# A change to a kernel

A Trainium2 kernel in raw Bass for eight cores. Each change is traced through the code before it is run; then its result is given, and at the end why.

## The inputs

From the reference program:

~~~python
D_MODEL = 2048
BATCH = 1
SEQ = 512
DEPTH = 1
CHUNK = 64
ATTN_WINDOW = 128
WINDOW_CHUNKS = ATTN_WINDOW // CHUNK
HEAD_DIM = 64
N_Q_HEADS = D_MODEL // (2 * HEAD_DIM)
N_KV_HEADS = 2
Q_PER_KV = N_Q_HEADS // N_KV_HEADS
ATTN_WIDTH = N_Q_HEADS * HEAD_DIM
KV_WIDTH = N_KV_HEADS * HEAD_DIM
POOL_WINDOWS = (2, 4, 8, 16)
POOL_WIDTH = D_MODEL // 2
N_POOL_GROUPS = len(POOL_WINDOWS)
POOL_GROUP = POOL_WIDTH // N_POOL_GROUPS
IN_WIDTH = ATTN_WIDTH + 2 * KV_WIDTH + POOL_WIDTH + 2 * D_MODEL
PEER_HEADS = 8
N_KEYS = 128
N_EXPERTS = N_KEYS * N_KEYS
PEER_QUERY_DIM = 256
PEER_HALF = PEER_QUERY_DIM // 2
PEER_TOPK = 16
PEER_TOKEN_BLOCK = 128
N_MOD = 6
RMS_EPS = 1e-6
kernel_name = "chunk_causal_hybrid_swa_pool_peer_block"
_drawn_inputs = setup_inputs
def setup_inputs(seed: int = 0) -> dict:
    key = jax.random.key(seed)
    ks = jax.random.split(key, 20)
    f32 = jnp.float32
    L, D = DEPTH, D_MODEL
    def nrm(k, shape, scale):
        return jax.random.normal(k, shape, f32) * scale
    return {
        "x": nrm(ks[0], (BATCH, SEQ, D), 1.0),
        "c": nrm(ks[1], (BATCH, D), 1.0),
        "w_ada": nrm(ks[2], (L, D, N_MOD * D), 0.5 * D ** -0.5),
        "b_ada": nrm(ks[3], (L, N_MOD * D), 0.01),
        "norm1_g": 1.0 + nrm(ks[4], (L, D), 0.05),
        "w_in": nrm(ks[5], (L, D, IN_WIDTH), D ** -0.5),
        "q_norm_g": 1.0 + nrm(ks[6], (L, HEAD_DIM), 0.05),
        "k_norm_g": 1.0 + nrm(ks[7], (L, HEAD_DIM), 0.05),
        "attn_sinks": nrm(ks[8], (L, N_Q_HEADS), 1.0),
        "pool_group_w": nrm(ks[9], (L, N_POOL_GROUPS, POOL_GROUP, POOL_GROUP), POOL_GROUP ** -0.5),
        "pool_scale": 1.0 + nrm(ks[10], (L, POOL_WIDTH), 0.1),
        "w_branch_attn": nrm(ks[11], (L, ATTN_WIDTH, D), ATTN_WIDTH ** -0.5),
        "w_branch_pool": nrm(ks[12], (L, POOL_WIDTH, D), POOL_WIDTH ** -0.5),
        "w_out": nrm(ks[13], (L, D, D), D ** -0.5),
        "norm2_g": 1.0 + nrm(ks[14], (L, D), 0.05),
        "w_query": nrm(ks[15], (L, D, PEER_HEADS * PEER_QUERY_DIM), D ** -0.5),
        "sub_keys": nrm(ks[16], (L, PEER_HEADS, 2, N_KEYS, PEER_HALF), PEER_HALF ** -0.5),
        "expert_down": nrm(ks[17], (L, N_EXPERTS, D), D ** -0.5),
        "expert_up": nrm(ks[18], (L, N_EXPERTS, D), (PEER_HEADS * PEER_TOPK) ** -0.5),
    }
def setup_inputs(seed=0):
    import zlib
    import numpy as np
    out = dict(_drawn_inputs(seed))
    spreads = {}
    factors = {'b_ada': 8.0,
     'norm1_g': 6.721,
     'q_norm_g': 8.0,
     'k_norm_g': 8.0,
     'attn_sinks': 8.0,
     'pool_scale': 3.853,
     'norm2_g': 8.0,
     'w_query': 3.842,
     'sub_keys': 3.865,
     'expert_down': 4.283,
     'expert_up': 3.845}
    for name, (base, spread) in spreads.items():
        noise = np.random.default_rng([zlib.crc32(name.encode()), seed]).standard_normal(out[name].shape)
        drawn = base * np.exp(spread * noise) if base else spread * noise
        out[name] = __import__('jax').numpy.asarray(drawn.astype(out[name].dtype))
    for name, factor in factors.items():
        out[name] = (out[name] * factor).astype(out[name].dtype)
    return out
~~~

## The kernel

This version passes the check below. Parts that the changes do not touch are left out, as marked.

~~~python
from contextlib import ExitStack
import numpy as np
import concourse.bass as bass
from concourse import mybir
F32 = mybir.dt.float32
U32 = mybir.dt.uint32
ALU = mybir.AluOpType
ACT = mybir.ActivationFunctionType
AX = mybir.AxisListType
P = 128
CORES = 8
D = 2048
C = D // P
T = 64
HD = 64
NQ, NKV = 16, 2
NH = NQ // NKV
AW, PW = NQ * HD, D // 2
WINDOWS = (2, 4, 8, 16)
NG = len(WINDOWS)
PG = PW // NG
PH, NK, TOPK = 8, 128, 16
PICKS = PH * TOPK // 2
HALF = D // 2
BANK = 512
EPS = 1e-6
SCALE = HD ** -0.5
MASKED = -1.0e30
NEG = -3.0e38
N_EXPERTS = NK * NK
SMALLEST_NORMAL = 2.0 ** -126
TILE = 2048
GROUPS = [("shift1_0", 8), ("shift1_1", 8), ("scale1_0", 8), ("scale1_1", 8),
          ("kv", 2), ("q", 8), ("pool", 8), ("ga_0", 8), ("ga_1", 8), ("gp_0", 8), ("gp_1", 8),
          ("wba_0", 4), ("wba_1", 4), ("wbp_0", 4), ("wbp_1", 4),
          ("gate1_0", 8), ("gate1_1", 8), ("out_0", 8), ("out_1", 8),
          ("shift2_0", 8), ("shift2_1", 8), ("scale2_0", 8), ("scale2_1", 8),
          ("query_0", 8), ("query_1", 8), ("gate2_0", 8), ("gate2_1", 8)]
FIRST, END, COUNT = {}, {}, dict(GROUPS)
# ... lines 40 to 43 left out
N_TILES = _n
RING = 12
PER = 4
PICK_GROUPS = PICKS // PER
SLOTS = TOPK // 2
def heads_of(g):
    first = g // 8 * 4 + g % 2 * 2
    return slice(first, first + 2)
def slots_of(g):
    first = g % 8 // 2
    return slice(first, SLOTS - first, SLOTS - 1 - 2 * first)
def column(n):
    g, head, slot = n // PER, n % PER // 2, n % 2
    slots = slots_of(g)
    return (heads_of(g).start + head) * SLOTS + slots.start + slot * slots.step
LEAD = 3
GATHERS = [("down", n) for n in range(PER * LEAD)]
for _g in range(PICK_GROUPS):
    GATHERS += [("up", PER * _g + n) for n in range(PER)]
    if _g + LEAD < PICK_GROUPS:
        GATHERS += [("down", PER * (_g + LEAD) + n) for n in range(PER)]
LEFT = [n % RING for n in range(N_TILES - RING, N_TILES)]
HOMES = 7
DOWN_RING, UP_RING = HOMES + 4, RING - 4
FINAL = [(0, 0, BANK), (1, 0, BANK // 2), (1, BANK // 2, BANK)]
VEC = [("c", C), ("b_shift1", C), ("b_scale1", C), ("b_shift2", C), ("b_scale2", C), ("g1", C), ("g2", C),
       ("pool_scale", PW // P), ("sinks", NH), ("q_g", HD), ("k_g", HD), ("mask", P), ("window", NG * T),
       ("ident", P), ("token", T), ("same_token", P), ("iota", TOPK), ("eps", 1)]
VCOL, _n = {}, 0
for _name, _w in VEC:
    VCOL[_name] = slice(_n, _n + _w)
    _n += _w
VEC_W = _n
def build(nc, stream, vec_in, gate_in, x_rows, pool_w, keys_t, down, up, out):
    ctx = ExitStack()
    with ctx:
        def sem(name):
            return ctx.enter_context(nc.semaphore(name))
        BASE, LIMIT, KB = 16512, 229368, 1024
        def at(name, shape, off, dt=F32):
            size = 4
            for n in shape[1:]:
                size *= n
            assert BASE + off + size <= LIMIT, (name, off, size)
            return nc.alloc_sbuf_tensor_at(name, shape, dt, offset=BASE + off)
        vec = at("vec", [P, VEC_W], 0)
        o = 4 * KB
        assert 4 * VEC_W <= o
        gate_rows = at("gate_rows", [2 * 4, 2 * BANK], o)
        small = at("small", [P, 640], o + 4 * KB)
        cond_rep = at("cond_rep", [P, C, T], o + 6 * KB + 512)
        home_mod = at("home_mod", [P, D], o + 10 * KB + 512)
        mod_row = [at(f"mod_row{k}", [P, 2, BANK], o + (10 + 4 * k) * KB + 512) for k in range(2)]
        o += 18 * KB + 512
        h_t = at("h_t", [P, C, P], o)
        h2_t = at("h2_t", [P, C, P], o)
        x1 = at("x1", [P, HALF], o + 8 * KB)
        gate = at("gate", [P, 2, BANK], o + 12 * KB)
        merged = at("merged", [P, HALF], o + 16 * KB)
        xn2 = at("xn2", [P, HALF], o + 16 * KB)
        m_t = at("m_t", [P, HALF // P, P], o + 20 * KB)
        x2_t = at("x2_t", [P, HALF // P, P], o + 20 * KB)
        sq2 = at("sq2", [P, HALF], o + 20 * KB)
        home_xn2 = at("home_xn2", [P, D], o + 16 * KB)
        home_h2t = at("home_h2t", [P, D], o)
        home_keys = at("home_keys", [P, D], o + 24 * KB)
        keys = at("keys", [P, 2 * PH, NK], o + 24 * KB)
        o += 32 * KB
        xr = at("xr", [P, D], o)
# ... lines 113 to 116 left out
        sc = at("sc", [P, 2, NH // 2, P], o + 22 * KB)
        p_t = at("p_t", [P, NH, P], o + 26 * KB)
        zp = at("zp", [P, PW], o + 30 * KB)
        pooled_t = at("pooled_t", [P, PW // P, T], o + 34 * KB)
        y_t = at("y_t", [P, AW // P, T], o + 36 * KB)
        yp_t = at("yp_t", [P, PW // P, T], o + 38 * KB)
        ga = at("ga", [P, 2, BANK], o + 40 * KB)
        gp = at("gp", [P, 2, BANK], o + 44 * KB)
        k_sq = at("k_sq", [P, NKV, HD], o + 48 * KB)
        kn = at("kn", [P, NKV, HD], o + 48 * KB + 512)
        v_rows = at("v_rows", [P, NKV * HD], o + 49 * KB)
        k_dup = at("k_dup", [P, NKV, 2, HD], o + 49 * KB + 512)
        k_t = at("k_t", [P, NKV, P], o + 50 * KB + 512)
        home_xr = at("home_xr", [P, D], o)
        home_query = at("home_query", [P, D], o + 8 * KB)
        q_rows = [at(f"q_rows{b}", [P, BANK], o + (8 + 2 * b) * KB) for b in range(2)]
        qr_t = [at(f"qr_t{b}", [P, 4, P], o + (12 + 2 * b) * KB) for b in range(2)]
        s_all = [at(f"s_all{b}", [P, 4, NK], o + (16 + 2 * b) * KB) for b in range(2)]
        s_rest = at("s_rest", [P, 4, NK], o + 20 * KB)
        cand = at("cand", [P, 2, TOPK, TOPK], o + 22 * KB)
        cand_rest = at("cand_rest", [P, 2, TOPK, TOPK], o + 24 * KB)
        pick = at("pick", [P, 4, TOPK, TOPK], o + 26 * KB)
        picked = at("picked", [P, 4, TOPK, TOPK], o + 30 * KB)
        val = at("val", [P, 4, TOPK], o + 34 * KB)
        val_at = at("val_at", [P, 4, TOPK], o + 34 * KB + 256, U32)
        val_at_f = at("val_at_f", [P, 4, TOPK], o + 34 * KB + 512)
        pos = at("pos", [P, 2, TOPK], o + 34 * KB + 768, U32)
        pos_ab = at("pos_ab", [P, 2, 2, TOPK], o + 35 * KB, U32)
        pos_f = at("pos_f", [P, 2, 2, TOPK], o + 35 * KB + 256)
        key_ij = at("key_ij", [P, 2, 2, TOPK], o + 35 * KB + 512)
        expert_f = at("expert_f", [P, 2 * 4, SLOTS], o + 41 * KB)
        no_row = at("no_row", [P, 4, SLOTS], o + 37 * KB + 640)
        down_f = at("down_f", [P, 4, SLOTS], o + 35 * KB + 768)
        up_rows = at("up_rows", [P, PICKS], o + 41 * KB + 256, U32)
        no_up = at("no_up", [P, PER], o + 41 * KB + 512)
        up_f = at("up_f", [P, PER], o + 41 * KB + 576)
        expert = at("expert", [P, PICKS], o + 36 * KB, U32)
        top = at("top", [P, 4, TOPK], o + 36 * KB + 256)
        weight = at("weight", [P, 4, TOPK], o + 36 * KB + 512)
        pick_weight = at("pick_weight", [P, 2 * 4, SLOTS], o + 41 * KB + 640)
        dots = at("dots", [P, PICKS], o + 36 * KB + 768)
        gelus = at("gelus", [P, PICKS], o + 37 * KB)
        acts = at("acts", [P, PICKS], o + 37 * KB + 256)
        products = [at("products_a", [P, D], o + 16 * KB), at("products_b", [P, D], o + 24 * KB)]
        home_last = at("home_last", [P, D], o + 42 * KB)
        DIAGS = 3
        diag = [at(f"diag{d}", [P, PER, T], o + (38 + d) * KB) for d in range(DIAGS)]
        o += 51 * KB + 512
        slot_pair = [at(f"slot_pair{s}", [P, 2 * TILE], o + 16 * KB * s) for s in range(RING // 2)]
        slot = [slot_pair[s // 2][:, s % 2 * TILE:(s % 2 + 1) * TILE] for s in range(RING)]
        homes = [home_xr, home_mod, home_xn2, home_last, home_h2t, home_keys, home_query]
        down_row = homes + [slot[s] for s in LEFT[:4]]
        up_row = [slot[s] for s in LEFT[4:]]
        def v(name):
            return vec[:, VCOL[name]]
        cursor = [0]
        def vector(width):
            cursor[0] += width
            assert cursor[0] <= 640
            return small[:, cursor[0] - width:cursor[0]]
        cond, c_sig = vector(C), vector(C)
        ss1, root1, rstd1 = vector(1), vector(1), vector(1)
        shift = [vector(C), vector(C)]
        scale = [vector(C), vector(C)]
        mul = [vector(C), vector(C)]
        k_ss, k_root, k_rstd = vector(NKV), vector(NKV), vector(NKV)
        q_ss, q_root, q_rstd = vector(NH), vector(NH), vector(NH)
        s_max, s_top, sink_d, sink_e, s_sum, s_den, s_inv = (vector(NH) for _ in range(7))
        ss2, root2, rstd2 = vector(1), vector(1), vector(1)
        w_sum, w_inv = vector(4), vector(4)
        low_banks = [ctx.enter_context(nc.psum_tensor(f"bank{b}", [P, BANK], F32)) for b in range(4)]
        h2_rows = ctx.enter_context(nc.psum_tensor("h2_rows", [P, 4 * BANK], F32))
        bank = [*low_banks, *(h2_rows[:, b * BANK:(b + 1) * BANK] for b in range(4))]
        def blocks(b, n):
            return bank[b][:, :].rearrange("p (n t) -> p n t", n=n)
# ... lines 192 to 194 left out
        x_taken, x1_loaded = sem("x_taken"), sem("x1_loaded")
        pair_landed = [sem(f"pair_landed{s}") for s in range(RING // 2)]
        tile_used = sem("tile_used")
        c_sig_ready, cond_ready = sem("c_sig_ready"), sem("cond_ready")
        ss1_ready, root1_ready, xn_ready = sem("ss1_ready"), sem("root1_ready"), sem("xn_ready")
# ... lines 200 to 213 left out
        av_done, y_ready = sem("av_done"), sem("y_ready")
        zp_ready, pooled_done, pooled_ready = sem("zp_ready"), sem("pooled_done"), sem("pooled_ready")
        linear_done, yp_ready = sem("linear_done"), sem("yp_ready")
        ga_ready, gp_ready = sem("ga_ready"), sem("gp_ready")
        wba_read, wbp_read, merged_ready = sem("wba_read"), sem("wbp_read"), sem("merged_ready")
        mt_done, mt_copied = sem("mt_done"), sem("mt_copied")
        gate1_ready, gate2_ready = sem("gate1_ready"), sem("gate2_ready")
        out_read, x1_ready = sem("out_read"), sem("x1_ready")
        ss2_ready, ss2_summed, root2_ready, xn2_ready = (sem("ss2_ready"), sem("ss2_summed"), sem("root2_ready"),
                                                         sem("xn2_ready"))
        x2t_done, x2t_copied = sem("x2t_done"), sem("x2t_copied")
        h2_even, h2_odd = sem("h2_even"), sem("h2_odd")
        h2r_done = sem("h2r_done")
        qr_copied, qrt_done, qrt_copied = sem("qr_copied"), sem("qrt_done"), sem("qrt_copied")
        sub_done, sub_copied = sem("sub_done"), sem("sub_copied")
        experts_ready, top_ready, top_exp = sem("experts_ready"), sem("top_ready"), sem("top_exp")
        down_landed = [sem(f"down_landed{s}") for s in range(DOWN_RING)]
        up_landed = [sem(f"up_landed{s}") for s in range(UP_RING)]
        acts_ready = sem("acts_ready")
        dots_done, gelu_done, diag_ready, ups_done = (sem("dots_done"), sem("gelu_done"), sem("diag_ready"),
                                                      sem("ups_done"))
        sum_done, ups_chosen = sem("sum_done"), sem("ups_chosen")
        final_ready, out_stored = sem("final_ready"), sem("out_stored")
        dve_step = sem("dve_step")
        def block_of(cc):
            return cc // 8 * 4 + cc % 4, cc // 4 % 2
        with nc.Block() as block:
            @block.sync
            def _(sp):
                def tiles(a, b):
                    for n in range(a, b, 2):
                        if n >= RING:
                            sp.wait_ge(tile_used, n - RING + 2)
                        sp.dma_start(slot_pair[n % RING // 2][:, :], stream[n // 2])\
                          .then_inc(pair_landed[n % RING // 2], 16)
                sp.dma_start(vec[:, :], vec_in).then_inc(vec_landed, 16)
                tiles(0, 2)
                sp.dma_start(xr[:, :], x_rows).then_inc(x_landed, 16)
                tiles(2, END["scale1_0"])
                sp.dma_start(pool_wt[:, :, :, :], pool_w).then_inc(pool_w_landed, 16)
                tiles(END["scale1_0"], END["wbp_1"])
                sp.dma_start(gate_rows[:, :], gate_in).then_inc(gate_landed, 16)
                tiles(END["wbp_1"], END["out_1"])
                sp.dma_start(keys[:, :, :], keys_t).then_inc(keys_landed, 16)
                tiles(END["out_1"], N_TILES)
                for n, (g, a, z) in enumerate(FINAL):
                    cols = slice(g * BANK + a, g * BANK + z)
                    sp.wait_ge(final_ready, n + 1)
                    sp.dma_start(out[:, cols], x1[:, cols]).then_inc(out_stored, 16)
                sp.wait_ge(out_stored, 16 * len(FINAL))
            @block.gpsimd
            def _(pool):
                for kind, n in GATHERS:
                    if kind == "down":
                        s = n % DOWN_RING
                        if n % (PICKS // 2) == 0:
                            pool.wait_ge(experts_ready, n // (PICKS // 2) + 1)
                        if n >= DOWN_RING:
                            pool.wait_ge(dots_done, n - DOWN_RING + 1)
                        elif n >= HOMES:
                            pool.wait_ge(tile_used, N_TILES - RING + n - HOMES + 1)
                        elif homes[n] is home_mod:
                            pool.wait_ge(cols_done, 4)
                        elif homes[n] is home_h2t:
                            pool.wait_ge(h2r_done, 1)
                        elif homes[n] is home_keys:
                            pool.wait_ge(sub_done, 2)
                        pool.indirect_dma_start(
                            down_row[s][:, :], None, down,
                            bass.IndirectOffsetOnAxis(ap=expert[:, column(n):column(n) + 1], axis=0),
                            bounds_check=N_EXPERTS - 1, oob_is_err=False).then_inc(down_landed[s], 16)
                    else:
                        s = n % UP_RING
                        if n % PER == 0:
                            pool.wait_ge(ups_chosen, n // PER + 1)
                        if n >= UP_RING:
                            pool.wait_ge(ups_done, n - UP_RING + 1)
                        else:
                            pool.wait_ge(tile_used, N_TILES - UP_RING + n + 1)
                        pool.indirect_dma_start(
                            up_row[s][:, :], None, up,
                            bass.IndirectOffsetOnAxis(ap=up_rows[:, n:n + 1], axis=0),
                            bounds_check=N_EXPERTS - 1, oob_is_err=False).then_inc(up_landed[s], 16)
            @block.tensor
            def _(pe):
                def product(name, b, lhs, t0=0, t1=None, opened=False):
                    count = COUNT[name]
                    for t in range(t0, count if t1 is None else t1):
                        n = FIRST[name] + t
                        pe.wait_ge(pair_landed[n % RING // 2], 16 * (n // RING + 1))
                        w = slot[n % RING].rearrange("p (c h n) -> p c h n", c=2, h=2)
                        for c in range(2):
                            cc = 2 * t + c
                            for h in range(2):
                                mm = pe.matmul(bank[b][h * T:(h + 1) * T, :], lhs(cc), w[:, c, h, :],
                                               start=(cc == 0 and not opened), stop=(cc == 2 * count - 1))
                        mm.then_inc(tile_used, 1)
                def cond_lhs(cc):
                    return cond_rep[:, cc, :]
                def gate_bias(b, row):
                    for h in range(2):
                        r = row + h
                        pe.matmul(bank[b][h * T:(h + 1) * T, :],
                                  gate_rows[:, BANK + r * T:BANK + (r + 1) * T], gate_rows[:, 0:BANK],
                                  start=True, stop=False)
                def mod_columns(k, b0):
                    for g in range(2):
                        for n in range(4):
                            mm = pe.transpose(bank[b0 + g][:, n * P:(n + 1) * P],
                                              mod_row[k][:, g, n * P:(n + 1) * P], ident)
                    mm.then_inc(cols_done, 1)
# ... lines 325 to 327 left out
                for g in range(2):
                    for h in range(2):
                        mm = pe.matmul(bank[2 + g][h * T:(h + 1) * T, :], ident[:, T:2 * T],
                                       xr[:, g * HALF + h * BANK:g * HALF + (h + 1) * BANK], start=True, stop=True)
                    mm.then_inc(x_taken, 1)
                product("shift1_0", 0, cond_lhs, t0=4)
# ... lines 334 to 349 left out
                for t in range(COUNT["kv"]):
                    n = FIRST["kv"] + t
                    pe.wait_ge(pair_landed[n % RING // 2], 16 * (n // RING + 1))
                    w = slot[n % RING].rearrange("p (c n) -> p c n", c=C // 2)
                    for c in range(C // 2):
                        cc = t * C // 2 + c
                        pe.wait_ge(*((h_odd, cc // 2 + 1) if cc % 2 else (h_even, cc // 2 + 1)))
                        mm = pe.matmul(bank[0][:, 0:2 * NKV * HD], h_t[:, cc, :], w[:, c, :],
                                       start=(cc == 0), stop=(cc == C - 1))
                    mm.then_inc(tile_used, 1)
                def h_own(cc):
                    return h_t[:, cc, T:2 * T]
                product("q", 1, h_own)
                for t in range(COUNT["pool"]):
                    n = FIRST["pool"] + t
                    pe.wait_ge(pair_landed[n % RING // 2], 16 * (n // RING + 1))
                    w = slot[n % RING].rearrange("p (c h n) -> p c h n", c=2, h=2)
                    for c in range(2):
                        cc = 2 * t + c
                        for h in range(2):
                            mm = pe.matmul(bank[2 + h][:, :], h_t[:, cc, :], w[:, c, h, :],
                                           start=(cc == 0), stop=(cc == C - 1))
                    mm.then_inc(tile_used, 1)
                pe.wait_ge(k_ready, 2)
                pe.wait_ge(cols_read, 1)
# ... lines 375 to 450 left out
                def half_columns(t):
                    def lhs(cc):
                        n, h = block_of(cc)
                        return t[:, n, h * T:(h + 1) * T]
                    return lhs
# ... lines 456 to 479 left out
                def h2_own(cc):
                    return h2_t[:, cc, 0:T]
                for cc in range(C):
                    pe.wait_ge(*((h2_odd, cc // 2 + 1) if cc % 2 else (h2_even, cc // 2 + 1)))
                    if cc % 2:
                        product("query_0", 0, h2_own, t0=cc // 2, t1=cc // 2 + 1)
                pe.wait_ge(cols_read, 4)
                def query_columns(b):
                    pe.wait_ge(qr_copied, b + 1)
                    for j in range(4):
                        mm = pe.transpose(bank[4 + 2 * b][:, j * P:(j + 1) * P],
                                          q_rows[b][:, j * P:(j + 1) * P], ident)
                    mm.then_inc(qrt_done, 1)
                def sub_scores(b):
                    pe.wait_ge(qrt_copied, b + 1)
                    for j in range(4):
                        for h in range(2):
                            head = 4 * b + 2 * h + j // 2
                            mm = pe.matmul(bank[5 + 2 * b][h * T:(h + 1) * T, j * NK:(j + 1) * NK],
                                           qr_t[b][:, j, h * T:(h + 1) * T], keys[:, 2 * head + j % 2, :],
                                           start=True, stop=True)
                    mm.then_inc(sub_done, 1)
# ... lines 502 to 521 left out
                def weighted_sum(n, g, rows):
                    for h in range(2):
                        mm = pe.matmul(bank[g][h * T:(h + 1) * T, :], diag[n // PER % DIAGS][:, n % PER, :],
                                       rows[:, h * BANK:(h + 1) * BANK], start=(n == 0), stop=(n == PICKS - 1))
                    return mm
                for n in range(PICKS):
                    s = n % UP_RING
                    if n % PER == 0:
                        pe.wait_ge(diag_ready, n + PER)
                    pe.wait_ge(up_landed[s], 16 * (n // UP_RING + 1))
                    left = weighted_sum(n, 0, up_row[s][:, 0:HALF])
                    right = weighted_sum(n, 1, up_row[s][:, HALF:D])
# ... lines 534 to 538 left out
            def _(act):
                act.wait_ge(vec_landed, 16)
                act.activation(c_sig, v("c"), ACT.Sigmoid).then_inc(c_sig_ready, 1)
                for g in range(2):
                    act.wait_ge(x_taken, g + 1)
                    act.activation(x1[:, g * BANK:(g + 1) * BANK], bank[2 + g][:, :], ACT.Copy).then_inc(x1_loaded, 1)
                act.wait_ge(ss1_ready, 1)
                act.activation(root1, ss1, ACT.Sqrt, bias=v("eps"), scale=1.0 / D).then_inc(root1_ready, 1)
# ... lines 547 to 549 left out
                def mod_rows(k, name, b0):
                    for g in range(2):
                        act.wait_ge(tile_used, END[f"{name}_{g}"])
                        act.activation(mod_row[k][:, g, :], bank[b0 + g][:, :], ACT.Copy).then_inc(rows_copied, 1)
                mod_rows(0, "shift1", 0)
# ... lines 555 to 557 left out
                for cc in range(1, C, 2):
                    act.activation(h_t[:, cc, :], h_t[:, cc, :], ACT.Identity, bias=shift[0][:, cc:cc + 1],
                                   scale=mul[0][:, cc:cc + 1]).then_inc(h_odd, 1)
                act.wait_ge(tile_used, END["kv"])
                act.activation(k_sq[:, :, :].rearrange("p a d -> p (a d)"), bank[0][:, 0:NKV * HD],
                               ACT.Square).then_inc(k_sq_ready, 1)
                act.activation(v_rows[:, :], bank[0][:, NKV * HD:2 * NKV * HD], ACT.Copy).then_inc(v_ready, 1)
                act.wait_ge(k_ss_ready, 1)
                act.activation(k_root, k_ss, ACT.Sqrt, bias=v("eps"), scale=1.0 / HD).then_inc(k_root_ready, 1)
                act.wait_ge(tile_used, END["q"])
                act.activation(q_sq[:, :, :].rearrange("p a d -> p (a d)"), bank[1][:, :],
                               ACT.Square).then_inc(q_sq_ready, 1)
                act.wait_ge(q_ss_ready, 1)
                act.activation(q_root, q_ss, ACT.Sqrt, bias=v("eps"), scale=1.0 / HD).then_inc(q_root_ready, 1)
                act.wait_ge(tile_used, END["pool"])
                for h in range(2):
                    act.activation(zp[:, h * BANK:(h + 1) * BANK], bank[2 + h][:, :], ACT.Copy).then_inc(zp_ready, 1)
                act.wait_ge(kt_done, 1)
                act.activation(k_t[:, :, :].rearrange("p a k -> p (a k)"), bank[4][:, 0:NKV * P],
# ... lines 577 to 589 left out
                for g in range(2):
                    act.wait_ge(tile_used, END[f"ga_{g}"])
                    act.activation(ga[:, g, :], bank[g][:, :], ACT.Sigmoid).then_inc(ga_ready, 1)
                act.wait_ge(av_done, 1)
                act.activation(y_t[:, :, :], blocks(7, AW // P), ACT.Copy).then_inc(y_ready, 1)
                for g in range(2):
                    act.wait_ge(tile_used, END[f"gp_{g}"])
                    act.activation(gp[:, g, :], bank[2 + g][:, :], ACT.Sigmoid).then_inc(gp_ready, 1)
                for g in range(2):
                    act.wait_ge(tile_used, END[f"gate1_{g}"])
                    act.activation(gate[:, g, :], bank[g][:, :], ACT.Copy).then_inc(gate1_ready, 1)
                for g in range(2):
# ... lines 602 to 619 left out
                def query_rows(b):
                    act.wait_ge(tile_used, END[f"query_{b}"])
                    act.activation(q_rows[b][:, :], bank[b][:, :], ACT.Copy).then_inc(qr_copied, 1)
                def query_scores(b):
                    act.wait_ge(qrt_done, b + 1)
                    act.activation(qr_t[b][:, :, :], blocks(4 + 2 * b, 4), ACT.Copy).then_inc(qrt_copied, 1)
                    act.wait_ge(sub_done, b + 1)
                    act.activation(s_all[b][:, :, :], blocks(5 + 2 * b, 4), ACT.Copy).then_inc(sub_copied, 1)
                query_rows(0)
                def top_weights(b):
                    act.wait_ge(top_ready, b + 1)
                    w = weight[:, 2 * b:2 * b + 2, :]
                    act.activation(w, w, ACT.Exp).then_inc(top_exp, 1)
# ... lines 633 to 637 left out
                for k in range(PICK_GROUPS):
                    act.wait_ge(dots_done, PER * (k + 1))
                    act.activation(gelus[:, PER * k:PER * (k + 1)], dots[:, PER * k:PER * (k + 1)],
                                   ACT.Gelu).then_inc(gelu_done, 1)
                    act.wait_ge(acts_ready, k + 1)
                    if k >= DIAGS:
                        act.wait_ge(ups_done, PER * (k - DIAGS + 1))
# ... lines 645 to 647 left out
                    if k == DIAGS:
                        for g in range(2):
                            act.wait_ge(tile_used, END[f"gate2_{g}"])
                            act.activation(gate[:, g, :], bank[2 + g][:, :], ACT.Copy).then_inc(gate2_ready, 1)
            @block.vector
            def _(dve):
                steps = [0]
                def step(ins):
                    steps[0] += 1
                    ins.then_inc(dve_step, 1)
                    dve.wait_ge(dve_step, steps[0])
                dve.wait_ge(c_sig_ready, 1)
                step(dve.tensor_tensor(cond, v("c"), c_sig, ALU.mult))
                dve.tensor_copy(cond_rep[:, :, :], cond.unsqueeze(2).to_broadcast([P, C, T])).then_inc(cond_ready, 1)
                dve.wait_ge(x_landed, 16)
                dve.tensor_tensor_reduce(h_t[:, :, :].rearrange("p c t -> p (c t)"), xr[:, :], xr[:, :], 1.0, 0.0,
# ... lines 664 to 668 left out
                def from_banks(dst, b0, bias, done):
                    dve.wait_ge(cols_done, done)
                    for g in range(2):
                        ins = dve.tensor_tensor(
                            dst[:, 8 * g:8 * g + 8].rearrange("p (h n) -> p n h", h=2),
                            blocks(b0 + g, 4)[:, :, 0:P:T],
                            bias[:, 8 * g:8 * g + 8].rearrange("p (h n) -> p n h", h=2), ALU.add)
                    return ins
                def modulation(k, shift_bank, scale_bank):
                    from_banks(shift[k], shift_bank, v(f"b_shift{k + 1}"), 2 * k + 1).then_inc(cols_read, 1)
                    from_banks(scale[k], scale_bank, v(f"b_scale{k + 1}"), 2 * k + 2).then_inc(cols_read, 1)
                    dve.wait_ge(cols_read, 2 * k + 2)
                    dve.scalar_tensor_tensor(out=mul[k], in0=scale[k], scalar=1.0, in1=v(f"g{k + 1}"),
                                             op0=ALU.add, op1=ALU.mult).then_inc(mod_ready, 1)
                    dve.wait_ge(mod_ready, k + 1)
# ... lines 684 to 692 left out
                dve.tensor_tensor(kn[:, :, :], bank[0][:, 0:NKV * HD].rearrange("p (a d) -> p a d", a=NKV),
                                  k_rstd.unsqueeze(2).to_broadcast([P, NKV, HD]), ALU.mult).then_inc(k_read, 1)
                dve.wait_ge(k_read, 1)
                for a in range(2):
                    dve.tensor_tensor(k_dup[:, :, a, :], kn[:, :, :],
                                      v("k_g").unsqueeze(1).to_broadcast([P, NKV, HD]), ALU.mult).then_inc(k_ready, 1)
                dve.wait_ge(q_sq_ready, 1)
                dve.tensor_reduce(q_ss, q_sq[:, :, :], AX.X, ALU.add).then_inc(q_ss_ready, 1)
# ... lines 701 to 708 left out
                def per_head(x):
                    return x.unsqueeze(2).to_broadcast([P, NH, P])
# ... lines 711 to 730 left out
                def merged_g(g):
                    return merged[:, g * BANK:(g + 1) * BANK]
                dve.wait_ge(ga_ready, 2)
                for g in range(2):
                    dve.wait_ge(tile_used, END[f"wba_{g}"])
                    dve.tensor_tensor(merged_g(g), ga[:, g, :], bank[g][:, :], ALU.mult).then_inc(wba_read, 1)
                dve.wait_ge(gp_ready, 2)
                for g in range(2):
                    dve.wait_ge(tile_used, END[f"wbp_{g}"])
                    dve.tensor_tensor(gp[:, g, :], gp[:, g, :], bank[2 + g][:, :], ALU.mult).then_inc(wbp_read, 1)
                dve.wait_ge(wba_read, 2)
# ... lines 742 to 746 left out
                for g in range(2):
                    dve.wait_ge(tile_used, END[f"out_{g}"])
                    dve.tensor_tensor(gate[:, g, :], gate[:, g, :], bank[2 + g][:, :], ALU.mult).then_inc(out_read, 1)
                    dve.wait_ge(out_read, g + 1)
# ... lines 751 to 766 left out
                def choose(b):
# ... lines 768 to 800 left out
                    w = weight[:, 2 * b:2 * b + 2, :]
                    dve.tensor_tensor(w, t, t[:, :, 0:1].to_broadcast([P, 2, TOPK]), ALU.subtract)\
                       .then_inc(top_ready, 1)
                    dve.tensor_scalar(pos_ab[:, :, 0, :], pos[:, :, :], 4, None, ALU.logical_shift_right)
                    step(dve.tensor_scalar(pos_ab[:, :, 1, :], pos[:, :, :], TOPK - 1, None, ALU.bitwise_and))
                    dve.tensor_copy(pos_f[:, :, :, :], pos_ab[:, :, :, :])
                    step(dve.tensor_copy(val_at_f[:, :, :], val_at[:, :, :]))
                    step(dve.tensor_tensor(
                        pick[:, :, :, :].rearrange("p j k m -> p (j k) m"),
                        pos_f[:, :, :, :].rearrange("p a s k -> p (a s k)").unsqueeze(2)
                        .to_broadcast([P, 4 * TOPK, TOPK]),
                        v("iota").unsqueeze(1).to_broadcast([P, 4 * TOPK, TOPK]), ALU.is_equal))
                    step(dve.tensor_tensor(
                        picked[:, :, :, :], pick[:, :, :, :],
                        val_at_f[:, :, :].unsqueeze(2).to_broadcast([P, 4, TOPK, TOPK]), ALU.mult))
                    step(dve.tensor_reduce(key_ij[:, :, :, :].rearrange("p a s k -> p (a s k)"),
                                           picked[:, :, :, :].rearrange("p j k m -> p (j k) m"), AX.X, ALU.add))
                    def halves(own, of):
                        for half in range(2):
                            heads = slice(4 * b + 2 * half, 4 * b + 2 * half + 2)
                            held = slice(half * T, (half + 1) * T)
                            for taker in range(2):
                                ins = own(of[taker * T:(taker + 1) * T, heads, :], held, slice(taker, TOPK, 2))
                        return ins
                    step(halves(lambda out, held, ranks: dve.scalar_tensor_tensor(
                        out=out, in0=key_ij[held, :, 0, ranks], scalar=float(NK),
                        in1=key_ij[held, :, 1, ranks], op0=ALU.mult, op1=ALU.add), expert_f))
                    dve.wait_ge(top_exp, b + 1)
                    two, four = slice(2 * b, 2 * b + 2), slice(4 * b, 4 * b + 4)
                    step(dve.tensor_reduce(w_sum[:, two], w, AX.X, ALU.add))
                    step(dve.reciprocal(w_inv[:, two], w_sum[:, two]))
                    step(dve.tensor_tensor(w, w, w_inv[:, two].unsqueeze(2).to_broadcast([P, 2, TOPK]), ALU.mult))
                    step(halves(lambda out, held, ranks: dve.scalar_tensor_tensor(
                        out=out, in0=weight[held, two, ranks], scalar=SMALLEST_NORMAL,
# ... lines 835 to 837 left out
                    step(dve.tensor_tensor(down_f[:, :, :], expert_f[:, four, :], no_row[:, :, :], ALU.add))
                    dve.tensor_copy(expert[:, b * PICKS // 2:(b + 1) * PICKS // 2],
                                    down_f[:, :, :].rearrange("p a k -> p (a k)")).then_inc(experts_ready, 1)
                choose(0)
                choose(1)
                def weighted(k):
                    cols = slice(PER * k, PER * (k + 1))
                    def pairs(x):
                        return x.rearrange("p (h s) -> p h s", h=2)
                    dve.wait_ge(gelu_done, k + 1)
                    dve.tensor_tensor(pairs(acts[:, cols]), pairs(gelus[:, cols]),
                                      pick_weight[:, heads_of(k), slots_of(k)], ALU.mult).then_inc(acts_ready, 1)
                    dve.wait_ge(acts_ready, k + 1)
                    step(dve.tensor_scalar(no_up[:, :], acts[:, cols], 0.0, float(N_EXPERTS), ALU.is_equal, ALU.mult))
                    step(dve.tensor_tensor(pairs(up_f[:, :]), expert_f[:, heads_of(k), slots_of(k)],
                                           pairs(no_up[:, :]), ALU.add))
                    dve.tensor_copy(up_rows[:, cols], up_f[:, :]).then_inc(ups_chosen, 1)
                dve.wait_ge(h2r_done, 1)
                for n in range(PICKS):
                    s = n % DOWN_RING
                    dve.wait_ge(down_landed[s], 16 * (n // DOWN_RING + 1))
                    if n >= 2:
                        dve.wait_ge(dots_done, n - 1)
                    dve.tensor_tensor_reduce(products[n % 2][:, :], down_row[s][:, :], h2_rows[:, :], 1.0, 0.0,
                                             ALU.mult, ALU.add, accum_out=dots[:, n:n + 1]).then_inc(dots_done, 1)
                    if n % PER == PER - 1:
                        weighted(n // PER)
                dve.wait_ge(gate2_ready, 2)
                for g, a, z in FINAL:
                    cols = slice(g * BANK + a, g * BANK + z)
                    dve.wait_ge(sum_done, g + 1)
                    step(dve.tensor_tensor(gate[:, g, a:z], gate[:, g, a:z], bank[g][:, a:z], ALU.mult))
                    dve.tensor_tensor(x1[:, cols], x1[:, cols], gate[:, g, a:z], ALU.add).then_inc(final_ready, 1)
def pair_tiles(w, col_a, col_b):
    k = w.shape[0] // P
    both = np.stack([w[:, col_a:col_a + BANK], w[:, col_b:col_b + BANK]], axis=1)
    return both.reshape(k // 2, 2, P, 2, BANK).transpose(0, 2, 1, 3, 4).reshape(k // 2, P, TILE)
def columns(vector):
    return vector.reshape(-1, P).T
def kernel(x, c, w_ada, b_ada, norm1_g, w_in, q_norm_g, k_norm_g, attn_sinks, pool_group_w, pool_scale,
           w_branch_attn, w_branch_pool, w_out, norm2_g, w_query, sub_keys, expert_down, expert_up):
    from concourse import bacc
# ... lines 880 to 887 left out
    for n, name in enumerate(("shift1", "scale1", "gate1", "shift2", "scale2", "gate2")):
        wide[name] = (ada, n * D)
    stream = np.empty((N_TILES, P, TILE), f32)
    for name, _ in GROUPS:
        part = stream[FIRST[name]:END[name]]
        if name == "kv":
            part[:] = w_z[:, o_k:o_p].reshape(2, C // 2, P, 2 * NKV * HD).transpose(0, 2, 1, 3).reshape(2, P, TILE)
        elif name == "q":
            part[:] = pair_tiles(w_z, 0, BANK)
        elif name == "pool":
            part[:] = pair_tiles(w_z, o_p, o_p + BANK)
        else:
            base, g = name.split("_")
            w, off = wide[base]
            part[:] = pair_tiles(w, off + int(g) * HALF, off + int(g) * HALF + BANK)
    stream = np.ascontiguousarray(stream.reshape(N_TILES // 2, 2, P, TILE).transpose(0, 2, 1, 3)
                                  .reshape(N_TILES // 2, P, 2 * TILE))
    bias = b_ada[0].reshape(6, D)
    vec = np.zeros((CORES, P, VEC_W), f32)
    for name, value in (("c", columns(c[0])), ("b_shift1", columns(bias[0])), ("b_scale1", columns(bias[1])),
# ... lines 908 to 913 left out
                        ("token", np.tile(np.eye(T, dtype=f32), (2, 1))),
                        ("same_token", np.tile(np.eye(T, dtype=f32), (2, 2))),
                        ("iota", np.arange(TOPK, dtype=f32)), ("eps", EPS)):
        vec[:, :, VCOL[name]] = value
    vec[0, :, VCOL["mask"]][:, 0:T] = MASKED
    for core in range(CORES):
# ... lines 920 to 925 left out
        vec[core, :, VCOL["window"]] = window.reshape(P, NG * T)
    gate_rows = np.zeros((8, 2 * BANK), f32)
    gate_rows[0:4, 0:BANK] = bias[2].reshape(4, BANK)
    gate_rows[4:8, 0:BANK] = bias[5].reshape(4, BANK)
# ... lines 930 to 940 left out
    args = [nc.dram_tensor(n, list(in_maps[0][n].shape), F32, kind="ExternalInput").ap()
            for n in ("stream", "vec_in", "gate_in", "x_rows", "pool_w", "keys_t", "down", "up")]
    out = nc.dram_tensor("out", [P, HALF], F32, kind="ExternalOutput").ap()
# ... lines 944 to 949 left out
~~~

## The check

Each version is built for the chip and then run in the instruction-level simulator with its race detector on. The run must end, and the outputs must be finite and agree with the reference within bounds. A version can fail by a data race, a semaphore race, a deadlock, NaN or inf, wrong values, a read of memory that it has not written, or a refusal by the build. The simulator fills memory that was never written with NaN and refuses most reads of bytes that still belong to an earlier tile.

## Change 1, to the kernel above

~~~diff
--- before.py
+++ after.py
@@ -64,7 +64,8 @@
         GATHERS += [("down", PER * (_g + LEAD) + n) for n in range(PER)]
 LEFT = [n % RING for n in range(N_TILES - RING, N_TILES)]
 HOMES = 7
-DOWN_RING, UP_RING = HOMES + 4, RING - 4
+LEFT_DOWN, LEFT_UP = LEFT[:2], LEFT[2:]
+DOWN_RING, UP_RING = HOMES + 2 + len(LEFT_DOWN), len(LEFT_UP) + 1
 FINAL = [(0, 0, BANK), (1, 0, BANK // 2), (1, BANK // 2, BANK)]
 VEC = [("c", C), ("b_shift1", C), ("b_scale1", C), ("b_shift2", C), ("b_scale2", C), ("g1", C), ("g2", C),
        ("pool_scale", PW // P), ("sinks", NH), ("q_g", HD), ("k_g", HD), ("mask", P), ("window", NG * T),
@@ -90,8 +91,9 @@
         o = 4 * KB
         assert 4 * VEC_W <= o
         gate_rows = at("gate_rows", [2 * 4, 2 * BANK], o)
-        small = at("small", [P, 640], o + 4 * KB)
-        cond_rep = at("cond_rep", [P, C, T], o + 6 * KB + 512)
+        cond_rep = at("cond_rep", [P, C, T], o + 4 * KB)
+        home_gate = at("home_gate", [P, D], o)
+        small = at("small", [P, 640], o + 8 * KB)
         home_mod = at("home_mod", [P, D], o + 10 * KB + 512)
         mod_row = [at(f"mod_row{k}", [P, 2, BANK], o + (10 + 4 * k) * KB + 512) for k in range(2)]
         o += 18 * KB + 512
@@ -157,7 +159,8 @@
         dots = at("dots", [P, PICKS], o + 36 * KB + 768)
         gelus = at("gelus", [P, PICKS], o + 37 * KB)
         acts = at("acts", [P, PICKS], o + 37 * KB + 256)
-        products = [at("products_a", [P, D], o + 16 * KB), at("products_b", [P, D], o + 24 * KB)]
+        home_picks = [at("home_scores", [P, D], o + 16 * KB), at("home_pick", [P, D], o + 24 * KB)]
+        unread = [at(f"unread{k}", [P, 8], o + 41 * KB + 896 + 32 * k) for k in range(2)]
         home_last = at("home_last", [P, D], o + 42 * KB)
         DIAGS = 3
         diag = [at(f"diag{d}", [P, PER, T], o + (38 + d) * KB) for d in range(DIAGS)]
@@ -165,8 +168,8 @@
         slot_pair = [at(f"slot_pair{s}", [P, 2 * TILE], o + 16 * KB * s) for s in range(RING // 2)]
         slot = [slot_pair[s // 2][:, s % 2 * TILE:(s % 2 + 1) * TILE] for s in range(RING)]
         homes = [home_xr, home_mod, home_xn2, home_last, home_h2t, home_keys, home_query]
-        down_row = homes + [slot[s] for s in LEFT[:4]]
-        up_row = [slot[s] for s in LEFT[4:]]
+        down_row = homes + home_picks + [slot[s] for s in LEFT_DOWN]
+        up_row = [slot[s] for s in LEFT_UP] + [home_gate]
         def v(name):
             return vec[:, VCOL[name]]
         cursor = [0]
@@ -270,8 +273,10 @@
                             pool.wait_ge(experts_ready, n // (PICKS // 2) + 1)
                         if n >= DOWN_RING:
                             pool.wait_ge(dots_done, n - DOWN_RING + 1)
+                        elif n >= HOMES + 2:
+                            pool.wait_ge(tile_used, N_TILES - RING + n - HOMES - 2 + 1)
                         elif n >= HOMES:
-                            pool.wait_ge(tile_used, N_TILES - RING + n - HOMES + 1)
+                            pool.wait_ge(experts_ready, 2)
                         elif homes[n] is home_mod:
                             pool.wait_ge(cols_done, 4)
                         elif homes[n] is home_h2t:
@@ -289,7 +294,7 @@
                         if n >= UP_RING:
                             pool.wait_ge(ups_done, n - UP_RING + 1)
                         else:
-                            pool.wait_ge(tile_used, N_TILES - UP_RING + n + 1)
+                            pool.wait_ge(tile_used, N_TILES - len(LEFT_UP) + min(n + 1, len(LEFT_UP)))
                         pool.indirect_dma_start(
                             up_row[s][:, :], None, up,
                             bass.IndirectOffsetOnAxis(ap=up_rows[:, n:n + 1], axis=0),
@@ -858,7 +863,7 @@
                     dve.wait_ge(down_landed[s], 16 * (n // DOWN_RING + 1))
                     if n >= 2:
                         dve.wait_ge(dots_done, n - 1)
-                    dve.tensor_tensor_reduce(products[n % 2][:, :], down_row[s][:, :], h2_rows[:, :], 1.0, 0.0,
+                    dve.tensor_tensor_reduce(unread[n % 2][:, 0:1].to_broadcast([P, D]), down_row[s][:, :], h2_rows[:, :], 1.0, 0.0,
                                              ALU.mult, ALU.add, accum_out=dots[:, n:n + 1]).then_inc(dots_done, 1)
                     if n % PER == PER - 1:
                         weighted(n // PER)
~~~

### Trace

**Step 1. Hunks in order.**
1. `LEFT_DOWN`, `LEFT_UP` split `LEFT` 2/10. `DOWN_RING` = 7+2+2 = 11 (was 11), `UP_RING` = 11 (was 8), so `up_landed` has 11 semaphores.
2. `cond_rep` and `small` swap places; `home_gate` [P, 2048] is laid over `gate_rows` and `cond_rep`.
3. `products` goes; `home_picks` takes its two places; `unread`, two 32-byte scraps, is new.
4. `down_row` = 7 homes, 2 `home_picks`, 2 slots; `up_row` = 10 slots and `home_gate`.
5. Down gathers 7 and 8 wait for `experts_ready` 2; 9 and 10 wait for `tile_used`.
6. The wait of the first up gathers changes to `min(n + 1, len(LEFT_UP))`.
7. The dot's elementwise output goes to a broadcast `unread` column.

**Step 2. Addresses.** Relative to BASE: `gate_rows` 4–8 KiB, `cond_rep` 8–12 KiB (16·64·4 = 4096 bytes), `small` 12–14.5 KiB (2560 bytes), `home_mod` from 14.5 KiB. `home_gate` is 4–12 KiB and stops where `small` starts. `unread` lies at 41 KiB+896 to +960; `pick_weight` ends at 640+256 = 896 and `home_last` starts at 42 KiB. No overlap among live buffers, and the total does not move.

**Step 3. Slots and tile waits.** The group counts add to 194, so `LEFT` = [2,3,…,11,0,1] for tiles 182…193. Down 9 waits for 194−12+9−7−2+1 = 183, which is tile 182 read (slot 2). Down 10 waits for 184 (slot 3). Up 0 waits for 194−10+1 = 185, tile 184, slot 4; up 9 for 194, tile 193, slot 1; up 10 also for 194. Each wait matches its slot.

**Step 4. Can the queue on gpsimd stall?** Downs 0–11 come first. Down 7 now needs choose(1); `choose(0)` and `choose(1)` both precede the dots loop on the vector engine, and the printed parts of `choose` wait on no gather. Down 11 waits for `dots_done` 1, which needs only down 0. Up 11 waits for `ups_done` 1 where up 8 did before, which is looser. PE reads `up_landed[s]` at 16·(n//11+1), agreeing with 11 slots: pick 11 is slot 0, count 32. No cycle appears.

**Step 5. Does the gather into `home_gate` overwrite live operands?** Up 10 waits for `tile_used` 194. `gate_bias` opens its bank with `start=True`, so it precedes that bank's product, and `cond_lhs` feeds the products. Matmuls complete in program order, as the Trainium skill's TensorE page states, so the last increment covers all of these reads. Overwriting is ordered.

**Step 6. Does the gather into `home_picks` overwrite live scratch?** `home_scores` covers 16–24 KiB: `s_all`, `s_rest`, `cand`. `home_pick` covers 24–32 KiB: `cand_rest`, `pick` and half of `picked`. The second `experts_ready` is the last instruction of choose(1), after the stepped `tensor_reduce` over `picked`. Nothing printed reads these buffers later. This is ordered too.

**Step 7. The dot's output.** `unread[n % 2][:, 0:1].to_broadcast([P, D])` has step 0 and 2048 elements, so the write count matches what the pattern promises. fp32, SBUF; one input from SBUF and one from PSUM, so the rule of one PSUM tensor input holds. Dot n reuses the scrap of dot n−2 after `dots_done` n−1. The Trainium skill does not say that a repeated output element is refused for VectorE. Some doubt about the builder stays; the value is never read.

**Step 8. What do the new rows hold when a gather skips a partition?** Both gathers use `bounds_check=N_EXPERTS - 1, oob_is_err=False`. Rows are pushed out on purpose: `no_up` is N_EXPERTS where `acts` is 0.0, and `up_f` = expert + `no_up` is then above 16383. `down_f` adds `no_row` likewise. A skipped partition keeps its former bytes, and the consumer still reads the full row. So each row needs finite former contents on all partitions that are read. The old homes and slots held loaded or computed values there.

**Step 9. `home_gate` under that rule.** `gate_rows` is `[2 * 4, 2 * BANK]`: 8 partitions, filled by one DMA. On partitions 8–127 the bytes 4–8 KiB have no other printed tenant, hence were never written; the simulator holds NaN there. Those are columns 0–1023 of `home_gate`, exactly `up_row[10][:, 0:HALF]`.

Up 10 is the first use: group 2, head 1, slot 1, for 128 partitions. A partition skips it if its act is 0. With `norm2_g` times 8 and `expert_down` times 4.283, a dot has a spread in the tens, and about half are negative; Gelu of a strongly negative number is 0 (or −0), so `is_equal` holds. Underflowed weights add more. Some of partitions 8–127 skip on any ordinary draw.

Then `weighted_sum(10, 0, …)` contracts over all 128 partitions. `diag` is 0 for the skipped one, yet 0·NaN = NaN, and every row of that token half's bank 0 sum becomes NaN. The next trip, pick 21, comes after the damage.

**Step 10. `home_picks` under the same rule.** Down 7 is group 1, head 3, slot 7, ranks 14 and 15: the lowest weights. With `w_query` and `sub_keys` near four times as large, scores spread by the hundred, so these weights readily fall below 2^-126 and the row is skipped. The kept bytes include `s_rest`, and for down 8 `cand_rest`. Their writes sit in the left-out part of `choose`; the names and `NEG = -3.0e38`, unused in printed lines, suggest entries replaced by `NEG`. If so, −3e38 times an h2 value near 8 overflows, the dot is inf or NaN, and times a zero weight in `weighted` it gives NaN. This is likely but rests on unseen lines; step 9 does not.

**Step 11. Weighing.** Addresses, slots, waits and queue order hold. The faults are in stale contents: a probable inf or NaN already at dot 7, and a NaN at up row 10 on every schedule, as nothing initialises columns 0–1023 of `home_gate` on partitions 8–127. The latter is also a read of unwritten memory, but it should show as NaN, as would the former. The forecast is NaN or inf, with the unwritten read as the alternative label.

Verdict before the run: it produces NaN or inf (chance of passing: 5 in 100).

### Result

The version was refused by the build.

~~~text
AssertionError: ISA TENSOR_TENSOR_REDUCE output 0 (unread0_123): the access pattern [[8, 128], [0, 2048]] ([step, count] pairs, steps in elements) names some elements more than once. No semaphore wait can go between two writes of one instruction, and bass does not define which of them stays (an accumulating DMA loses additions). Name each element once, or split the instruction into several, each waiting for the one before to complete.
  line 949, in kernel: build(nc, *args, out)
  line 657, in build: @block.vector
  line 866, in _: dve.tensor_tensor_reduce(unread[n % 2][:, 0:1].to_broadcast([P, D]), down_row[s][:, :], h2_rows[:, :], 1.0, 0.0,
~~~

## Trying a fix

The message names `unread0_123`, output 0 of the dot: [[8, 128], [0, 2048]] is 128 partitions in rows of 8 elements, then one element named 2048 times. The change's `to_broadcast([P, D])` output sets it off; no other printed output repeats. A repair that keeps the dot one instruction needs 2048 distinct elements without reclaiming `home_picks`. `down_row[s]` offers them: only its dot reads it, and the next gather there waits for that dot's `dots_done`. Steps 9 and 10 also name stale bytes behind skipped rows: columns 0–1023 of `home_gate` on partitions 8–127 have no printed writer, and `s_rest` and `cand_rest` likely hold `NEG`. These need finite contents before the gathers: a clear before `gate_in` loads, and one each before down gathers 7 and 8.

~~~diff
--- before.py
+++ after.py
@@ -161,5 +161,4 @@
         acts = at("acts", [P, PICKS], o + 37 * KB + 256)
         home_picks = [at("home_scores", [P, D], o + 16 * KB), at("home_pick", [P, D], o + 24 * KB)]
-        unread = [at(f"unread{k}", [P, 8], o + 41 * KB + 896 + 32 * k) for k in range(2)]
         home_last = at("home_last", [P, D], o + 42 * KB)
         DIAGS = 3
@@ -238,4 +237,5 @@
         sum_done, ups_chosen = sem("sum_done"), sem("ups_chosen")
         final_ready, out_stored = sem("final_ready"), sem("out_stored")
+        gate_cleared, picks_cleared = sem("gate_cleared"), sem("picks_cleared")
         dve_step = sem("dve_step")
         def block_of(cc):
@@ -256,4 +256,5 @@
                 sp.dma_start(pool_wt[:, :, :, :], pool_w).then_inc(pool_w_landed, 16)
                 tiles(END["scale1_0"], END["wbp_1"])
+                sp.wait_ge(gate_cleared, 1)
                 sp.dma_start(gate_rows[:, :], gate_in).then_inc(gate_landed, 16)
                 tiles(END["wbp_1"], END["out_1"])
@@ -267,4 +268,6 @@
             @block.gpsimd
             def _(pool):
+                pool.memset(home_gate[:, 0:2 * BANK], 0.0).then_inc(gate_cleared, 1)
+                pool.wait_ge(gate_cleared, 1)
                 for kind, n in GATHERS:
                     if kind == "down":
@@ -278,4 +281,6 @@
                         elif n >= HOMES:
                             pool.wait_ge(experts_ready, 2)
+                            pool.memset(down_row[n][:, :], 0.0).then_inc(picks_cleared, 1)
+                            pool.wait_ge(picks_cleared, n - HOMES + 1)
                         elif homes[n] is home_mod:
                             pool.wait_ge(cols_done, 4)
@@ -864,5 +869,5 @@
                     if n >= 2:
                         dve.wait_ge(dots_done, n - 1)
-                    dve.tensor_tensor_reduce(unread[n % 2][:, 0:1].to_broadcast([P, D]), down_row[s][:, :], h2_rows[:, :], 1.0, 0.0,
+                    dve.tensor_tensor_reduce(down_row[s][:, :], down_row[s][:, :], h2_rows[:, :], 1.0, 0.0,
                                              ALU.mult, ALU.add, accum_out=dots[:, n:n + 1]).then_inc(dots_done, 1)
                     if n % PER == PER - 1:
~~~

The output now names each element once, at the address its input came from, and both clears are waited for before a load or gather lands. No space is added. A partition skipped on several trips keeps a product and is multiplied by h2 again, at most six times in all; with h2 near 100 at worst this stays far below fp32's limit. The remaining risks are a refusal of the in-place output and an unseen use of the cleared bytes. Chance of passing: 82 in 100.

The patched version passed the check.

The run confirms that the in-place output builds and that the patched version passes; it was not run on a chip. The patch cures the fault and keeps `home_picks` and `home_gate`. Each clear holds the gathers behind it on the Pool queue until it is done, and the load of `gate_in` waits for the first clear. The clears before down gathers 7 and 8 rest on a guess at left-out lines of `choose`, and "near 100" is an estimate.

## Why change 1 failed

The deciding rule comes from the build's message: one instruction's output may name each element only once. The Trainium skill's page on DMA states a like rule for a DMA's destination. That nobody reads the value makes no difference to this check. Before the change `products[n % 2][:, :]` kept to the rule, being a full `[P, D]` row with a distinct element for each result.

On a chip. The build refuses this version, so no program exists and nothing reaches a chip.

The trace in hindsight. Step 7 went wrong. It reached the deciding operand, noted "step 0 and 2048 elements", and, though it kept "Some doubt about the builder", let it pass because "the write count matches" and "the value is never read". Step 11 then gave a refusal by the build no place in its forecast. Count and later use do not make a repeated output legal; `[:, 0:1].to_broadcast([P, D])` in the output position showed the repetition.

Steps 9 and 10 concern events after the build, so they could not come first, and no run showed either. Step 9's addresses hold: `gate_rows` fills 8 partitions, and the rest of its space has no printed writer. Its "token half" is wrong: in `weighted_sum` the index `h` picks a half of the columns, so one such NaN row would reach the whole of bank 0. Step 11 states the NaN of up row 10 without its condition: it needs a skipped partition, which depends on the data.

The patched version removes both hazards with `pool.memset`, on `home_gate[:, 0:2 * BANK]` before the gate load and on each of the two `home_picks` rows before its first gather. It passed with all the clears in place, so the pass does not show that either hazard would have struck.

To carry over. When a change shrinks an unwanted VectorE output to a broadcast column, write out its [step, count] pairs: a step of 0 with a count above 1 in an output is refused by the build even if the value is never read.
